# Hybrid layer: stick-breaking attention, Conformer convolution, gated output projection, RMS norms

A Trainium2 kernel in Tile, and a series of changes to it. Each change is traced through the code, then its result is given.

The kernel transposes x on the Tensor engine, splits it into high and low float32r parts, and forms the chunk 0 values in a manually ordered prologue of sixteen blocks while the RMS roots are computed. `norm` then rewrites `h_hi` and `h_lo` with the normalized activations, and the list `steps` streams weight blocks, most of them through the two-slot pools `raws`, `his` and `los` into three-product matmuls. Attention and the depthwise convolution run as background work between those units. The output projection combines seven block products built from sums of weight and activation blocks, and `finish` applies the post norm and adds the residual. Slot release and tracked reads and writes order the engines, with the Tensor engine, and in the prologue also the Vector and Scalar engines, held to code order.

## The reference

~~~python
import math
import jax, jax.numpy as jnp
from jax import lax
import numpy as np
D_MODEL = 2048
BATCH = 1
SEQ = 512
DEPTH = 1
D_MIX = D_MODEL
ATTN_WIDTH = D_MIX // 2
CONV_WIDTH = D_MIX - ATTN_WIDTH
HEAD_DIM = 128
N_ATTN_HEADS = ATTN_WIDTH // HEAD_DIM
CONV_KERNEL = 31
Q_BLOCK = 128
RMS_EPS = 1e-6
LN_EPS = 1e-5
IN_SPLITS = [ATTN_WIDTH, 2 * ATTN_WIDTH, 3 * ATTN_WIDTH, 4 * ATTN_WIDTH,
             4 * ATTN_WIDTH + CONV_WIDTH, 4 * ATTN_WIDTH + 2 * CONV_WIDTH]
D_IN = 4 * ATTN_WIDTH + 3 * CONV_WIDTH
kernel_name = "hybrid_stickbreak_conformer_layer"
def _rmsnorm(x, g):
    xf = x.astype(jnp.float32)
    y = xf * lax.rsqrt(jnp.mean(xf * xf, axis=-1, keepdims=True) + RMS_EPS)
    return (y * g.astype(jnp.float32)).astype(x.dtype)
def _layernorm(x, g, b):
    xf = x.astype(jnp.float32)
    mu = jnp.mean(xf, axis=-1, keepdims=True)
    var = jnp.mean(jnp.square(xf - mu), axis=-1, keepdims=True)
    y = (xf - mu) * lax.rsqrt(var + LN_EPS)
    return (y * g.astype(jnp.float32) + b.astype(jnp.float32)).astype(x.dtype)
def _stick_breaking_attention(q, k, v):
    B, S, H, D = q.shape
    n_blk = S // Q_BLOCK
    scale = 1.0 / math.sqrt(D)
    kh = k.transpose(0, 2, 1, 3)
    vh = v.transpose(0, 2, 1, 3)
    qb = q.reshape(B, n_blk, Q_BLOCK, H, D).transpose(1, 0, 3, 2, 4)
    starts = jnp.arange(n_blk, dtype=jnp.int32) * Q_BLOCK
    key_pos = jnp.arange(S, dtype=jnp.int32)
    def one_block(args):
        qblk, t0 = args
        z = jnp.einsum('bhqd,bhkd->bhqk', qblk, kh,
                       preferred_element_type=jnp.float32) * scale
        q_pos = t0 + jnp.arange(Q_BLOCK, dtype=jnp.int32)
        causal = key_pos[None, :] < q_pos[:, None]
        log_1m_beta = jnp.where(causal, -jax.nn.softplus(z), 0.0)
        suffix = lax.cumsum(log_1m_beta, axis=3, reverse=True) - log_1m_beta
        log_a = jax.nn.log_sigmoid(z) + suffix
        a = jnp.where(causal, jnp.exp(log_a), 0.0).astype(vh.dtype)
        o = jnp.einsum('bhqk,bhkd->bhqd', a, vh, preferred_element_type=jnp.float32)
        return o.astype(vh.dtype)
    out = lax.map(one_block, (qb, starts))
    return out.transpose(1, 0, 3, 2, 4).reshape(B, S, H * D)
def _conformer_conv(u, g_glu, conv_w, conv_b, ln_g, ln_b, w_pw2, b_pw2):
    h = u * jax.nn.sigmoid(g_glu)
    C = h.shape[-1]
    h = lax.conv_general_dilated(
        h, conv_w.astype(h.dtype), window_strides=(1,),
        padding=[(CONV_KERNEL - 1, 0)],
        dimension_numbers=('NWC', 'WIO', 'NWC'),
        feature_group_count=C) + conv_b
    h = _layernorm(h, ln_g, ln_b)
    h = jax.nn.silu(h)
    return h @ w_pw2 + b_pw2
def setup_inputs(seed: int = 0) -> dict:
    key = jax.random.key(seed)
    ks = jax.random.split(key, 11)
    x = jax.random.normal(ks[0], (BATCH, SEQ, D_MODEL), jnp.float32)
    g_pre = 1.0 + 0.02 * jax.random.normal(ks[1], (D_MODEL,), jnp.float32)
    w_in = jax.random.normal(ks[2], (D_MODEL, D_IN), jnp.float32) * D_MODEL ** -0.5
    conv_w = jax.random.normal(ks[3], (CONV_KERNEL, 1, CONV_WIDTH), jnp.float32) * CONV_KERNEL ** -0.5
    conv_b = 0.02 * jax.random.normal(ks[4], (CONV_WIDTH,), jnp.float32)
    ln_g = 1.0 + 0.02 * jax.random.normal(ks[5], (CONV_WIDTH,), jnp.float32)
    ln_b = 0.02 * jax.random.normal(ks[6], (CONV_WIDTH,), jnp.float32)
    w_pw2 = jax.random.normal(ks[7], (CONV_WIDTH, CONV_WIDTH), jnp.float32) * CONV_WIDTH ** -0.5
    b_pw2 = 0.02 * jax.random.normal(ks[8], (CONV_WIDTH,), jnp.float32)
    w_out = jax.random.normal(ks[9], (D_MIX, D_MODEL), jnp.float32) * D_MIX ** -0.5
    g_post = 1.0 + 0.02 * jax.random.normal(ks[10], (D_MODEL,), jnp.float32)
    return {"x": x, "g_pre": g_pre, "w_in": w_in, "conv_w": conv_w, "conv_b": conv_b,
            "ln_g": ln_g, "ln_b": ln_b, "w_pw2": w_pw2, "b_pw2": b_pw2,
            "w_out": w_out, "g_post": g_post}
def reference(x, g_pre, w_in, conv_w, conv_b, ln_g, ln_b, w_pw2, b_pw2, w_out, g_post):
    B, S, _ = x.shape
    for _layer in range(DEPTH):
        h = _rmsnorm(x, g_pre)
        proj = h @ w_in
        q, k, v, z_att, u, g_glu, z_conv = jnp.split(proj, IN_SPLITS, axis=-1)
        q = q.reshape(B, S, N_ATTN_HEADS, HEAD_DIM)
        k = k.reshape(B, S, N_ATTN_HEADS, HEAD_DIM)
        v = v.reshape(B, S, N_ATTN_HEADS, HEAD_DIM)
        y_att = _stick_breaking_attention(q, k, v) * jax.nn.silu(z_att)
        y_conv = _conformer_conv(u, g_glu, conv_w, conv_b, ln_g, ln_b,
                                 w_pw2, b_pw2) * jax.nn.silu(z_conv)
        y = jnp.concatenate([y_att, y_conv], axis=-1) @ w_out
        x = x + _rmsnorm(y, g_post)
    return x
_drawn_inputs = setup_inputs
def setup_inputs(seed=0):
    import zlib
    import numpy as np
    out = dict(_drawn_inputs(seed))
    spreads = {}
    factors = {'conv_b': 2.804, 'ln_g': 4.752, 'ln_b': 5.604, 'b_pw2': 3.722, 'g_post': 4.055}
    for name, (base, spread) in spreads.items():
        noise = np.random.default_rng([zlib.crc32(name.encode()), seed]).standard_normal(out[name].shape)
        drawn = base * np.exp(spread * noise) if base else spread * noise
        out[name] = __import__('jax').numpy.asarray(drawn.astype(out[name].dtype))
    for name, factor in factors.items():
        out[name] = (out[name] * factor).astype(out[name].dtype)
    return out
~~~

## The kernel

This version passes the check below.

~~~python
import math
from collections import deque
from contextlib import ExitStack, nullcontext
from functools import partial
import concourse.bass as bass
import concourse.tile as tile
from concourse import mybir
from concourse._compat import with_exitstack
from concourse.masks import make_identity
F32 = mybir.dt.float32
F32R = mybir.dt.float32r
AF = mybir.ActivationFunctionType
ALU = mybir.AluOpType
P = 128
S = 512
D = 2048
KT = D // P
NT = S // P
WID = 1024
CT = WID // P
NH = 8
TAPS = 31
RMS_EPS = 1e-6
LN_EPS = 1e-5
QK_SCALE = 1.0 / math.sqrt(128.0)
LN_EXP = "natural_log_exp_and_others"
C_Q, C_K, C_V, C_ZA, C_U, C_G, C_ZC = (i * WID for i in range(7))
Z_OFF = {3: 0, 2: 512, 0: 896, 1: 1024}
A_OFF = {0: 0, 1: 512, 3: 896, 2: 1024}
ZW = 1280
SOFTMAX_TICKS, SPLIT_TICKS = 4, 2
LATER = 300
SUMS_FROM = 8
@with_exitstack
def hybrid_layer(
    ctx: ExitStack,
    tc: tile.TileContext,
    x: bass.AP,
    g_pre: bass.AP,
    w_in: bass.AP,
    conv_w: bass.AP,
    conv_b: bass.AP,
    ln_g: bass.AP,
    ln_b: bass.AP,
    w_pw2: bass.AP,
    b_pw2: bass.AP,
    w_out: bass.AP,
    g_post: bass.AP,
    out: bass.AP,
):
    nc = tc.nc
    xf = x.flatten_outer_dims()
    of = out.flatten_outer_dims()
    const = ctx.enter_context(tc.tile_pool(name="const", bufs=1))
    act8 = ctx.enter_context(tc.tile_pool(name="act8", bufs=8))
    raws = ctx.enter_context(tc.tile_pool(name="raws", bufs=2))
    his = ctx.enter_context(tc.tile_pool(name="his", bufs=2))
    los = ctx.enter_context(tc.tile_pool(name="los", bufs=2))
    t2p = ctx.enter_context(tc.tile_pool(name="t2p", bufs=32))
    small = ctx.enter_context(tc.tile_pool(name="small", bufs=4))
    dram = ctx.enter_context(tc.tile_pool(name="dram", bufs=1, space=bass.MemoryType.DRAM))
    mmp = ctx.enter_context(tc.tile_pool(name="mmp", bufs=4, space=bass.MemoryType.PSUM))
    start = ExitStack()
    trp = start.enter_context(tc.tile_pool(name="trp", bufs=4, space=bass.MemoryType.PSUM))
    early = start.enter_context(tc.tile_pool(name="early", bufs=1))
    att = ExitStack()
    def t2(name, dt=F32):
        return t2p.tile([P, S], dt, tag="t2", name=name)
    def late(name, dt=F32):
        return late_pool.tile([P, S], dt, tag="late", name=name)
    def mm(name):
        return mmp.tile([P, S], F32, tag="mm", name=name)
    def f32(ap):
        return ap.bitcast(F32)
    def split(hi, lo, src, scale=None):
        if scale is None:
            nc.scalar.activation(hi, src, AF.Copy)
            nc.vector.tensor_tensor(out=lo, in0=src, in1=f32(hi), op=ALU.subtract)
        else:
            nc.scalar.activation(hi, src, AF.Copy, scale=scale)
            nc.vector.scalar_tensor_tensor(
                out=lo, in0=src, scalar=scale, in1=f32(hi), op0=ALU.mult, op1=ALU.subtract
            )
    def rsqrt_table(y, v):
        nc.scalar.activation(y, v, AF.Ln)
        nc.scalar.activation(y, y, AF.Exp, scale=-0.5)
    def rsqrt_step(y, v, t):
        if v.shape[1] == 1:
            nc.vector.scalar_tensor_tensor(
                out=t, in0=y, scalar=v, in1=y, op0=ALU.mult, op1=ALU.mult
            )
        else:
            nc.vector.tensor_tensor(out=t, in0=y, in1=y, op=ALU.mult)
            nc.vector.tensor_tensor(out=t, in0=t, in1=v, op=ALU.mult)
        nc.vector.tensor_scalar(out=t, in0=t, scalar1=-0.5, scalar2=1.5, op0=ALU.mult, op1=ALU.add)
        nc.vector.tensor_tensor(out=y, in0=y, in1=t, op=ALU.mult)
    def rsqrt(y, v, t):
        rsqrt_table(y, v)
        rsqrt_step(y, v, t)
    nc.scalar.preload_act_table_set(LN_EXP)
    ident = const.tile([P, P], F32, name="ident")
    make_identity(nc, ident)
    mean_f = const.tile([P, 1], F32, name="mean_f")
    nc.gpsimd.memset(mean_f, 1.0 / WID)
    mean_w = const.tile([P, P], F32R, name="mean_w")
    nc.gpsimd.tensor_copy(mean_w, mean_f.to_broadcast([P, P]))
    xts = [[t2(f"x{m}_{j}") for j in range(4)] for m in range(NT)]
    def load_x(m, j):
        nc.sync.dma_start(xts[m][j], xf[m * P : (m + 1) * P, j * S : (j + 1) * S])
    h_hi = [act8.tile([P, 4, S], F32R, tag="act", name=f"h_hi{j}") for j in range(4)]
    h_lo = [act8.tile([P, 4, S], F32R, tag="act", name=f"h_lo{j}") for j in range(4)]
    g_rows = early.tile([KT, P], F32, name="g_rows")
    g_col = const.tile([P, KT], F32, name="g_col")
    def turn_g():
        ps = trp.tile([P, S], F32, tag="tr", name="g_ps")
        nc.tensor.transpose(ps[:, :KT], g_rows, ident[:KT, :KT])
        nc.vector.tensor_copy(g_col, ps[:, :KT])
    NV = TAPS + 4
    V_CB, V_LG, V_LB, V_PB = TAPS, TAPS + 1, TAPS + 2, TAPS + 3
    vec = const.tile([P, CT, NV], F32, name="vec")
    rows = early.tile([NV, WID], F32, name="rows")
    def load_vectors():
        nc.sync.dma_start(rows[0:TAPS, :], conv_w.rearrange("k o c -> (k o) c"))
        for i, src in ((V_CB, conv_b), (V_LG, ln_g), (V_LB, ln_b), (V_PB, b_pw2)):
            nc.sync.dma_start(rows[i : i + 1, :], src[None, :])
    def turn_vectors():
        ps = trp.tile([P, S], F32, tag="tr", name="vec_ps")
        for c in range(CT):
            nc.tensor.transpose(
                ps[:, c * NV : (c + 1) * NV], rows[:, c * P : (c + 1) * P], ident[:NV, :NV],
            )
        nc.vector.tensor_copy(
            vec, ps[:, : CT * NV].rearrange("p (c v) -> p c v", v=NV)
        )
    sums = [small.tile([P, 4], F32, tag="ss", name=f"ss{m}") for m in range(NT)]
    def square(m, j, eng=None):
        junk = t2(f"junk{m}_{j}")
        total = sums[m][:, j : j + 1]
        if eng is None:
            nc.scalar.activation(junk, xts[m][j], AF.Square, accum_out=total)
        else:
            eng.tensor_tensor_reduce(
                out=junk, in0=xts[m][j], in1=xts[m][j], scale=1.0, scalar=0.0,
                op0=ALU.mult, op1=ALU.add, accum_out=total,
            )
    roots = {}
    def root_table(m):
        v = small.tile([P, 1], F32, tag="v", name=f"v{m}")
        y = small.tile([P, 1], F32, tag="y", name=f"y{m}")
        nc.vector.reduce_sum(out=v, in_=sums[m], axis=mybir.AxisListType.X)
        nc.vector.tensor_scalar(
            out=v, in0=v, scalar1=1.0 / D, scalar2=RMS_EPS, op0=ALU.mult, op1=ALU.add
        )
        rsqrt_table(y, v)
        roots[m] = y, v
    def root(m):
        y, v = roots[m]
        rsqrt_step(y, v, small.tile([P, 1], F32, tag="t", name=f"t{m}"))
        return y
    whole = {}
    def turn_x(m, j):
        ps = trp.tile([P, S], F32, tag="tr", name=f"xT{m}_{j}")
        for i in range(4):
            cs = slice(i * P, (i + 1) * P)
            nc.tensor.transpose(ps[:, cs], xts[m][j][:, cs], ident)
        if m == 0:
            whole[j] = early.tile([P, 4, S], F32, tag="whole", bufs=3, name=f"xw{j}")
        src = ps.rearrange("p (i t) -> p i t", i=4)
        ms = slice(m * P, (m + 1) * P)
        hi, lo = h_hi[j][:, :, ms], h_lo[j][:, :, ms]
        nc.scalar.activation(hi, src, AF.Copy)
        return (
            lambda: nc.vector.tensor_tensor(out=lo, in0=src, in1=f32(hi), op=ALU.subtract),
            lambda: nc.scalar.copy(whole[j][:, :, ms], src),
        )
    rbc = []
    def broadcast_roots():
        ps = trp.tile([P, S], F32, tag="tr", name="r_ps")
        for m in range(NT):
            wide = t2(f"rw{m}")[:, :P]
            nc.vector.tensor_copy(wide, roots[m][0].to_broadcast([P, P]))
            nc.tensor.transpose(ps[:, m * P : (m + 1) * P], wide, ident)
        rbc.append(t2("rbc"))
        nc.scalar.copy(rbc[0], ps)
    def norm(k):
        x = whole[k // 4][:, k % 4, :]
        nc.vector.scalar_tensor_tensor(
            out=x, in0=x, scalar=g_col[:, k : k + 1], in1=rbc[0], op0=ALU.mult, op1=ALU.mult
        )
        split(h_hi[k // 4][:, k % 4, :], h_lo[k // 4][:, k % 4, :], x)
    floor = [0]
    def stream(src, kn, name, ahead=2000):
        ahead = min(ahead, tc.cur_priority - floor[0])
        with tc.high_priority(offset=ahead) if ahead > 0 else nullcontext():
            raw, hi, lo = fetch(src, kn, name)
            split(hi, lo, raw)
        return hi, lo
    def fetch(src, kn, name):
        n = src.shape[1]
        raw = raws.tile([P, kn, n], F32, tag="raw", name=f"r_{name}")
        hi = his.tile([P, kn, n], F32R, tag="hi", name=f"h_{name}")
        lo = los.tile([P, kn, n], F32R, tag="lo", name=f"l_{name}")
        nc.sync.dma_start(raw, src.rearrange("(k p) c -> p k c", p=P))
        return raw, hi, lo
    steps = []
    latest = [None]
    class Step:
        def __init__(self, load, units):
            self.load, self.units = load, units
    def mm3(ps, w, a, first, last):
        (wh, wl), (ah, al) = w, a
        nc.tensor.matmul(ps, wh, ah, start=first, stop=False)
        nc.tensor.matmul(ps, wh, al, start=False, stop=False)
        latest[0] = nc.tensor.matmul(ps, wl, ah, start=False, stop=last).ins
    def h_at(k, lo=0, hi=S):
        return h_hi[k // 4][:, k % 4, lo:hi], h_lo[k // 4][:, k % 4, lo:hi]
    def pair(c0, post, name):
        ps = {}
        def unit(half, i):
            def go(w):
                hi, lo = w
                if half == 0:
                    ps[i] = mm(f"{name}_{i}")
                cs = slice(i * P, (i + 1) * P)
                for k in range(8):
                    mm3(
                        ps[i], (hi[:, k, cs], lo[:, k, cs]), h_at(half * 8 + k),
                        half == 0 and k == 0, half == 1 and k == 7,
                    )
                if half == 1:
                    post(i, ps[i])
            return go
        for half in range(2):
            src = w_in[half * 1024 : (half + 1) * 1024, c0 : c0 + 256]
            steps.append(Step(
                lambda src=src, half=half: stream(src, 8, f"{name}{half}"),
                [unit(half, 0), unit(half, 1)],
            ))
    bgq = deque()
    sig, conv = {}, {}
    def post_g(c):
        def post(i, ps):
            sig[c + i] = t2(f"sig{c + i}")
            nc.scalar.activation(sig[c + i], ps, AF.Sigmoid)
        return post
    def post_u(c):
        def post(i, ps):
            ct = c + i
            hg = hgp.tile([P, TAPS - 1 + S], F32, tag="hg", name=f"hg{ct}")
            nc.gpsimd.memset(hg[:, : TAPS - 1], 0.0)
            nc.vector.tensor_tensor(out=hg[:, TAPS - 1 :], in0=ps, in1=sig.pop(ct), op=ALU.mult)
            acc = t2(f"acc{ct}")
            conv[ct] = acc
            bgq.append(lambda: nc.vector.tensor_scalar(
                out=acc, in0=hg[:, 0:S], scalar1=vec[:, ct, 0:1],
                scalar2=vec[:, ct, V_CB : V_CB + 1], op0=ALU.mult, op1=ALU.add,
            ))
            for j in range(1, TAPS):
                bgq.append(lambda j=j: nc.vector.scalar_tensor_tensor(
                    out=acc, in0=hg[:, j : j + S], scalar=vec[:, ct, j : j + 1], in1=acc,
                    op0=ALU.mult, op1=ALU.add,
                ))
            bgq.append(lambda: add_to_sum(ct))
        return post
    s_hi, s_lo = {}, {}
    ln_sums = {}
    def add_to_sum(c):
        if c == 1:
            ln_sums[0] = t2("ln_sum")
            nc.gpsimd.tensor_tensor(out=ln_sums[0], in0=conv[0], in1=conv[1], op=ALU.add)
        elif c > 1:
            nc.gpsimd.tensor_tensor(out=ln_sums[0], in0=ln_sums[0], in1=conv[c], op=ALU.add)
    def mean_of(src, name):
        hi, lo = late(f"{name}_hi", F32R), late(f"{name}_lo", F32R)
        split(hi, lo, src)
        ps = op2.tile([P, S], F32, tag="o2", name=f"ln_{name}")
        nc.tensor.matmul(ps, mean_w, hi, start=True, stop=False)
        nc.tensor.matmul(ps, mean_w, lo, start=False, stop=True)
        return ps
    def layer_norm():
        mu = mean_of(ln_sums[0], "mu")
        yield
        sqs = [late(f"ln_sq{c}") for c in range(CT)]
        for c in range(CT):
            nc.vector.tensor_tensor(out=conv[c], in0=conv[c], in1=mu, op=ALU.subtract)
            nc.scalar.activation(sqs[c], conv[c], AF.Square)
            if c >= 2:
                eng = nc.gpsimd if c % 2 == 0 else nc.vector
                eng.tensor_tensor(out=sqs[c % 2], in0=sqs[c % 2], in1=sqs[c], op=ALU.add)
            yield
        nc.vector.tensor_tensor(out=sqs[0], in0=sqs[0], in1=sqs[1], op=ALU.add)
        var = mean_of(sqs[0], "var")
        v, y, t = late("ln_v"), late("ln_y"), late("ln_t")
        nc.vector.tensor_scalar_add(v, var, LN_EPS)
        tc.keep_in_program_order(nc.scalar.preload_act_table_set(LN_EXP))
        rsqrt(y, v, t)
        yield
        for c in range(CT):
            nc.vector.tensor_tensor(out=conv[c], in0=conv[c], in1=y, op=ALU.mult)
            nc.scalar.activation(
                conv[c], conv[c], AF.Silu, scale=vec[:, c, V_LG : V_LG + 1],
                bias=vec[:, c, V_LB : V_LB + 1],
            )
            yield
        for c in range(CT):
            s_hi[c], s_lo[c] = late(f"s_hi{c}", F32R), t2(f"s_lo{c}", F32R)
            split(s_hi[c], s_lo[c], conv[c])
            yield
    v_hi, v_lo, q_parts, k_parts, o_raw = {}, {}, {}, {}, {}
    heads_ready, ticks = deque(), [0]
    def v_src(chunk, kg):
        return w_in[kg * S : (kg + 1) * S, C_V + chunk * S : C_V + (chunk + 1) * S]
    def v_load(chunk, kg):
        return stream(v_src(chunk, kg), 4, f"v{chunk}{kg}")
    def v_block(chunk, kg, m, ps, w):
        hi, lo = w
        for i in range(4):
            k = kg * 4 + i
            ah, al = h_at(k, m * P, (m + 1) * P)
            first, last = k == 0, k == KT - 1
            nc.tensor.matmul(ps, ah, hi[:, i, :], start=first, stop=False)
            nc.tensor.matmul(ps, ah, lo[:, i, :], start=False, stop=False)
            nc.tensor.matmul(ps, al, hi[:, i, :], start=False, stop=last)
        if kg == 3:
            a, b = t2(f"v_hi{chunk}_{m}", F32R), t2(f"v_lo{chunk}_{m}", F32R)
            v_hi[chunk, m], v_lo[chunk, m] = a, b
            split(a, b, ps, scale=roots[m][0] if chunk == 0 else None)
    def values(chunk):
        ps = {}
        def unit(kg, ms):
            def go(w):
                for m in ms:
                    if kg == 0:
                        ps[m] = mm(f"v{chunk}_{m}")
                    v_block(chunk, kg, m, ps[m], w)
            return go
        for kg in range(4):
            steps.append(Step(
                lambda kg=kg: v_load(chunk, kg), [unit(kg, (0, 1)), unit(kg, (2, 3))]
            ))
    def post_q(h):
        def post(i, ps):
            a, b = t2(f"q_hi{h + i}", F32R), t2(f"q_lo{h + i}", F32R)
            q_parts[h + i] = a, b
            split(a, b, ps, scale=QK_SCALE)
        return post
    def post_k(h):
        def post(i, ps):
            a, b = t2(f"k_hi{h + i}", F32R), t2(f"k_lo{h + i}", F32R)
            k_parts[h + i] = a, b
            split(a, b, ps)
            heads_ready.append((h + i, ticks[0] + 2))
        return post
    def keep_past(t):
        for b in range(NT):
            o = Z_OFF[b] + b * P
            blk = t[:, o : o + P]
            nc.gpsimd.affine_select(
                out=blk, in_=blk, compare_op=ALU.is_gt, fill=0.0, base=0,
                pattern=[[-1, P]], channel_multiplier=1,
            )
    def attend(h):
        (qh, ql), (kh, kl) = q_parts.pop(h), k_parts.pop(h)
        chunk, hs = h // 4, slice((h % 4) * P, (h % 4 + 1) * P)
        z = zp.tile([P, 3 * S], F32, tag="z", name=f"z{h}")
        for b in (3, 2, 0, 1):
            w = (b + 1) * P
            ts = slice(b * P, (b + 1) * P)
            mm3(z[:, Z_OFF[b] : Z_OFF[b] + w], (qh[:, ts], ql[:, ts]), (kh[:, :w], kl[:, :w]),
                True, True)
        t1 = attp.tile([P, ZW], F32, tag="t1", name=f"t1_{h}")
        t3 = attp.tile([P, ZW], F32, tag="t3", name=f"t3_{h}")
        zz = z[:, :ZW]
        tc.keep_in_program_order(nc.scalar.preload_act_table_set(LN_EXP))
        nc.scalar.activation(t1, zz, AF.Abs)
        nc.scalar.activation(t1, t1, AF.Exp, scale=-1.0)
        nc.scalar.activation(t1, t1, AF.Ln, bias=1.0)
        nc.vector.scalar_tensor_tensor(
            out=t1, in0=zz, scalar=0.0, in1=t1, op0=ALU.max, op1=ALU.add
        )
        keep_past(t1)
        for b in range(NT):
            sl = slice(Z_OFF[b], Z_OFF[b] + (b + 1) * P)
            src = t1[:, sl][:, ::-1]
            nc.vector.tensor_tensor_scan(
                out=t3[:, sl][:, ::-1], data0=src, data1=src, initial=0.0,
                op0=ALU.add, op1=ALU.bypass,
            )
        nc.vector.tensor_tensor(out=t3, in0=zz, in1=t3, op=ALU.subtract)
        nc.scalar.activation(t3, t3, AF.Exp)
        keep_past(t3)
        yield
        aps = zp.tile([P, 3 * S], F32, tag="z", name=f"aT{h}")
        for sb in range(NT):
            for b in range(sb, NT):
                o = A_OFF[sb] + (b - sb) * P
                i = Z_OFF[b] + sb * P
                nc.tensor.transpose(aps[:, o : o + P], t3[:, i : i + P], ident)
        ah = attp.tile([P, ZW], F32R, tag="ah", name=f"ah{h}")
        al = attp.tile([P, ZW], F32R, tag="al", name=f"al{h}")
        split(ah, al, aps[:, :ZW])
        yield
        o_ps = op.tile([P, S], F32, tag="o", name=f"o_ps{h}")
        for sb in range(NT):
            w = (NT - sb) * P
            asl = slice(A_OFF[sb], A_OFF[sb] + w)
            mm3(o_ps[:, sb * P :], (v_hi[chunk, sb][:, hs], v_lo[chunk, sb][:, hs]),
                (ah[:, asl], al[:, asl]), sb == 0, sb == NT - 1)
        o_raw[h] = t2(f"o{h}")
        nc.scalar.copy(o_raw[h], o_ps)
        yield
    def attention():
        while True:
            while not heads_ready or ticks[0] < heads_ready[0][1]:
                yield
            h = heads_ready.popleft()[0]
            stages = attend(h)
            for wait in (SOFTMAX_TICKS, SPLIT_TICKS, 0):
                next(stages)
                for _ in range(wait):
                    yield
    def post_za(h):
        def post(i, ps):
            sz = t2(f"sz{h + i}")
            nc.scalar.activation(sz, ps, AF.Silu)
            o = o_raw[h + i]
            nc.gpsimd.tensor_tensor(out=o, in0=o, in1=sz, op=ALU.mult)
        return post
    szc = {}
    def post_zc(c):
        def post(i, ps):
            szc[c + i] = t2(f"szc{c + i}")
            nc.scalar.activation(szc[c + i], ps, AF.Silu)
        return post
    def pointwise(t):
        def unit(i):
            def go(w):
                hi, lo = w
                c = 2 * t + i
                ps = mm(f"pw{c}")
                cs = slice(i * P, (i + 1) * P)
                for k in range(CT):
                    mm3(ps, (hi[:, k, cs], lo[:, k, cs]), (s_hi[k], s_lo[k]), k == 0, k == CT - 1)
                yc = szc[c]
                nc.vector.scalar_tensor_tensor(
                    out=yc, in0=ps, scalar=vec[:, c, V_PB : V_PB + 1], in1=yc,
                    op0=ALU.add, op1=ALU.mult,
                )
            return go
        src = w_pw2[:, t * 256 : (t + 1) * 256]
        steps.append(Step(lambda: stream(src, 8, f"pw{t}"), [unit(0), unit(1)]))
    HT = S // 2
    form = {}
    partial_form = []
    def y_raw(k, half):
        t = o_raw[k] if k < CT else szc[k - CT]
        return t[:, half * HT : (half + 1) * HT]
    def make_form(q):
        hi = act8.tile([P, CT, HT], F32R, tag="act", name=f"f_hi{q}")
        lo = act8.tile([P, CT, HT], F32R, tag="act", name=f"f_lo{q}")
        form[q] = hi, lo
        tt = nc.vector.tensor_tensor
        plain = {1: (0, 0), 2: (CT, 0), 4: (CT, 1)}
        if q in plain:
            k0, half = plain[q]
            for k in range(CT):
                split(hi[:, k], lo[:, k], y_raw(k0 + k, half))
            return
        if q in (5, 7):
            partial_form[:] = [
                t2(f"form{q}_{j}").rearrange("p (i t) -> p i t", i=2) for j in range(4)
            ]
        for k in range(CT):
            f = partial_form[k // 2][:, k % 2]
            if q == 5:
                tt(out=f, in0=y_raw(k, 1), in1=y_raw(CT + k, 1), op=ALU.subtract)
            elif q == 6:
                tt(out=f, in0=f, in1=y_raw(k, 0), op=ALU.subtract)
            elif q == 3:
                tt(out=f, in0=f, in1=y_raw(CT + k, 0), op=ALU.add)
            else:
                tt(out=f, in0=y_raw(k, 0), in1=y_raw(k, 1), op=ALU.subtract)
            if k % 2:
                j = k // 2
                split(hi[:, k - 1 : k + 1], lo[:, k - 1 : k + 1], partial_form[j])
    yg, xr, gp = {}, {}, {}
    ssy = const.tile([P, NT, 4], F32, name="ssy")
    def load_final():
        for e in range(4):
            gp[e] = fin.tile([P, S], F32, tag="gp", bufs=4, name=f"gp{e}")
            nc.sync.dma_start(gp[e], g_post[e * S : (e + 1) * S].partition_broadcast(P))
    def load_residual(m):
        xr[m] = act8.tile([P, 4, S], F32, tag="act", name=f"xr{m}")
        nc.sync.dma_start(xr[m], xf[m * P : (m + 1) * P, :].rearrange("t (e c) -> t e c", e=4))
    SUMS = ((5, (0, 0), (0, 1)), (6, 5, (1, 1)), (4, 6, (1, 0)), (7, (0, 1), (1, 1)))
    PLAIN = {1: (0, 0), 3: (1, 1), 2: (1, 0)}
    ORDER = (1, 5, 6, 3, 2, 7, 4)
    w_sum = {}
    sumq = deque()
    def w_block(r, c, p, kg):
        rows = slice((r * 2 + kg) * S, (r * 2 + kg + 1) * S)
        cols = slice((2 * p + c) * S, (2 * p + c + 1) * S)
        return w_out[rows, cols].rearrange("(k p) c -> p k c", p=P)
    def plan_sums():
        for q, base, more in SUMS:
            for accumulate in (False, True):
                for p in range(2):
                    for kg in range(2):
                        def go(q=q, base=base, more=more, accumulate=accumulate, p=p, kg=kg):
                            if accumulate:
                                return nc.gpsimd.dma_start(
                                    w_sum[q, p, kg], w_block(*more, p, kg), accum_op=ALU.add
                                )
                            w_sum[q, p, kg] = dram.tile([P, 4, S], F32, name=f"ws{q}{p}{kg}")
                            return nc.gpsimd.dma_start(
                                w_sum[q, p, kg],
                                w_sum[base, p, kg] if isinstance(base, int)
                                else w_block(*base, p, kg),
                            )
                        sumq.append(go)
    plan_sums()
    turn = [0]
    def parts(name):
        turn[0] += 1
        if turn[0] % 3 == 0:
            return (
                fin.tile([P, 4, S], F32R, tag="hi", bufs=1, name=f"h_{name}"),
                fin.tile([P, 4, S], F32R, tag="lo", bufs=1, name=f"l_{name}"),
            )
        return (
            his.tile([P, 4, S], F32R, tag="hi", name=f"h_{name}"),
            los.tile([P, 4, S], F32R, tag="lo", name=f"l_{name}"),
        )
    def load_w(q, p, kg):
        name = f"w{q}{p}{kg}"
        n = ORDER.index(q)
        if (p, kg) == (1, 0) and n + 1 < len(ORDER):
            make_form(ORDER[n + 1])
        ahead = min(2000, tc.cur_priority - floor[0])
        with tc.high_priority(offset=ahead):
            raw = raws.tile([P, 4, S], F32, tag="raw", name=f"r_{name}")
            nc.sync.dma_start(raw, w_block(*PLAIN[q], p, kg) if q in PLAIN else w_sum[q, p, kg])
            hi, lo = parts(name)
            split(hi, lo, raw)
        return hi, lo
    banks = {}
    def keep(tag, m, e, name):
        yg[m, e] = t2(f"{name}{m}_{e}")
        return yg[m, e]
    def square_sum(m, e, src):
        junk = fin.tile([P, S], F32, tag="junk", bufs=1, name=f"jy{m}_{e}")
        nc.scalar.activation(junk, src, AF.Square, accum_out=ssy[:, m, e : e + 1])
    def product_done(q, p, i):
        m1, m2 = i, 2 + i
        a, b = banks.get(("a", p, i)), banks.get(("b", p, i))
        tt = nc.vector.tensor_tensor
        if q == 1:
            nc.scalar.copy(keep("s1", m1, 2 * p, "s1_"), a)
        elif q == 5:
            nc.scalar.copy(keep("t5", m2, 2 * p + 1, "t5_"), b)
        elif q == 6:
            nc.scalar.copy(keep("r", m1, 2 * p + 1, "r_"), a)
        elif q == 3:
            c12 = yg[m1, 2 * p + 1]
            tt(out=c12, in0=b, in1=c12, op=ALU.subtract)
            done(m1, 2 * p + 1)
        elif q == 2:
            c11 = yg[m1, 2 * p]
            tt(out=c11, in0=banks["c", p, i], in1=c11, op=ALU.add)
            done(m1, 2 * p)
        elif q == 7:
            c22 = yg[m2, 2 * p + 1]
            tt(out=c22, in0=c22, in1=a, op=ALU.subtract)
            done(m2, 2 * p + 1)
        else:
            e = 2 * p
            c21 = keep("c21", m2, e, "c21_")
            square_sum(m2, e, a)
            scaled = partial(nc.vector.tensor_tensor, out=c21, in0=a, in1=gp[e], op=ALU.mult)
            if p == 0:
                scaled()
                sum_most(m2)
                finish(m1, 2, lambda: None)
            else:
                with tc.manual_schedule(engines={mybir.EngineType.DVE}):
                    finish(m2, 2, scaled)
            return
        if q == 2 and p == 1:
            sum_most(m1)
    def done(m, e):
        square_sum(m, e, yg[m, e])
        nc.vector.tensor_tensor(out=yg[m, e], in0=yg[m, e], in1=gp[e], op=ALU.mult)
    def bank(q, p, i):
        which = {1: "a", 6: "a", 7: "a", 4: "a", 5: "b", 3: "b", 2: "c"}[q]
        if q in (1, 2, 5):
            pool, tag = (mmp, "mm") if q == 1 else (op2, "o2")
            banks[which, p, i] = pool.tile([P, S], F32, tag=tag, name=f"{which}{p}{i}")
        return banks[which, p, i]
    def product(q):
        first, last = q in (1, 2, 5), q in (4, 2, 3)
        def run(w, p, kg, i):
            if kg == 0:
                bank(q, p, i)
            ps = bank_of(q, p, i)
            hi, lo = w
            fh, fl = form[q]
            for k in range(4):
                kk = kg * 4 + k
                ts = slice(i * P, (i + 1) * P)
                st, en = first and kk == 0, kk == CT - 1
                nc.tensor.matmul(ps, fh[:, kk, ts], hi[:, k, :], start=st, stop=False, skip_group_check=True)
                nc.tensor.matmul(ps, fh[:, kk, ts], lo[:, k, :], start=False, stop=False, skip_group_check=True)
                nc.tensor.matmul(ps, fl[:, kk, ts], hi[:, k, :], start=False, stop=en, skip_group_check=True)
            if kg == 1:
                product_done(q, p, i)
            elif q == ORDER[0] and (p, i) == (0, 0):
                tc.keep_in_program_order(nc.scalar.preload_act_table_set(LN_EXP))
        def bank_of(q, p, i):
            which = {1: "a", 6: "a", 7: "a", 4: "a", 5: "b", 3: "b", 2: "c"}[q]
            return banks[which, p, i]
        held = []
        for p in range(2):
            for kg in range(2):
                if q == 4 and p == 1:
                    if kg == 0:
                        units = [lambda w: held.append(w)]
                    else:
                        def half(i):
                            def go(w):
                                run(held[0], 1, 0, i)
                                run(w, 1, 1, i)
                            return go
                        units = [half(0), half(1)]
                else:
                    units = [
                        lambda w, p=p, kg=kg, i=i: run(w, p, kg, i) for i in range(2)
                    ]
                if q == 4 and (p, kg) in ((0, 0), (0, 1)):
                    rest = units[1]
                    units[1] = lambda w, rest=rest, kg=kg: (rest(w), load_residual(2 * kg), load_residual(2 * kg + 1))
                steps.append(Step(lambda q=q, p=p, kg=kg: load_w(q, p, kg), units))
    most = {}
    def sum_most(m):
        v = const.tile([P, 1], F32, name=f"fv{m}")
        nc.vector.tensor_tensor(out=v, in0=ssy[:, m, 0:1], in1=ssy[:, m, 1:2], op=ALU.add)
        nc.vector.tensor_tensor(out=v, in0=v, in1=ssy[:, m, 3:4], op=ALU.add)
        nc.vector.tensor_scalar(
            out=v, in0=v, scalar1=1.0 / D, scalar2=RMS_EPS, op0=ALU.mult, op1=ALU.add
        )
        most[m] = v
    def finish(m, left, scaled):
        v = most[m]
        y = small.tile([P, 1], F32, tag="y", name=f"fy{m}")
        t = small.tile([P, 1], F32, tag="t", name=f"ft{m}")
        nc.vector.scalar_tensor_tensor(
            out=v, in0=ssy[:, m, left : left + 1], scalar=1.0 / D, in1=v, op0=ALU.mult, op1=ALU.add
        )
        scaled()
        rsqrt(y, v, t)
        for e in range(4):
            o = xr[m][:, e, :]
            if e == 1 or e == 3 and m < 3:
                nc.scalar.mul(yg[m, e], yg[m, e], y)
                nc.gpsimd.tensor_tensor(out=o, in0=yg[m, e], in1=o, op=ALU.add)
            else:
                nc.vector.scalar_tensor_tensor(
                    out=o, in0=yg[m, e], scalar=y, in1=o, op0=ALU.mult, op1=ALU.add
                )
            nc.sync.dma_start(of[m * P : (m + 1) * P, e * S : (e + 1) * S], o)
    def heads(t):
        pair(C_Q + t * 256, post_q(2 * t), f"q{t}")
        pair(C_K + t * 256, post_k(2 * t), f"k{t}")
    def gates_a(t):
        pair(C_ZA + t * 256, post_za(2 * t), f"za{t}")
    def gates_c(t):
        pair(C_ZC + t * 256, post_zc(2 * t), f"zc{t}")
    def conv_in(t):
        pair(C_G + t * 256, post_g(2 * t), f"g{t}")
        pair(C_U + t * 256, post_u(2 * t), f"u{t}")
    conv_in(0)
    heads(0)
    conv_in(1)
    heads(1)
    values(1)
    conv_in(2)
    heads(2)
    conv_in(3)
    heads(3)
    gates_a(0)
    gates_a(1)
    gates_c(0)
    gates_a(2)
    n_norm = len(steps)
    gates_c(1)
    gates_c(2)
    gates_c(3)
    gates_a(3)
    n_in = len(steps)
    for t in range(4):
        pointwise(t)
    n_pw = len(steps)
    for q in ORDER:
        product(q)
    ctx.enter_context(tc.manual_schedule(engines={mybir.EngineType.PE}))
    ps0 = [mm(f"v0_{m}") for m in range(NT)]
    with tc.manual_schedule(engines={mybir.EngineType.DVE, mybir.EngineType.Activation}):
        w0 = {}
        def load_w0(kg, eng=nc.sync):
            raw, hi, lo = (
                raws.tile([P, 4, S], F32, tag="raw", name=f"r_v0{kg}"),
                his.tile([P, 4, S], F32R, tag="hi", name=f"h_v0{kg}"),
                los.tile([P, 4, S], F32R, tag="lo", name=f"l_v0{kg}"),
            )
            w0[kg] = raw, hi, lo
            if kg == 0:
                for i in range(4):
                    eng.dma_start(raw[:, i], v_src(0, 0)[i * P : (i + 1) * P, :])
            else:
                eng.dma_start(raw, v_src(0, kg).rearrange("(k p) c -> p k c", p=P))
        def part(kg, i):
            raw, hi, lo = w0[kg]
            k = kg * 4 + i
            split(hi[:, i], lo[:, i], raw[:, i], g_col[:, k : k + 1])
        nc.sync.dma_start(g_rows, g_pre.rearrange("(k p) -> k p", p=P))
        load_x(0, 0)
        load_w0(0, nc.scalar)
        for m in range(1, NT):
            load_x(m, 0)
        for m in range(NT):
            load_x(m, 1)
        load_w0(1)
        for m in range(NT):
            load_x(m, 2)
        for m in range(NT):
            load_x(m, 3)
        floor[0] = tc.cur_priority
        turn_g()
        blocks = [(kg, m) for kg in range(4) for m in range(NT)]
        squares = {}
        for n, (j, m) in enumerate((j, m) for j in range(4) for m in range(NT)):
            squares.setdefault(n * 3 // 8, []).append((m, j, nc.vector if n % 2 else None))
        def turn_block(n):
            if n < len(blocks):
                kg, m = blocks[n]
                return turn_x(m, kg)
            return ()
        for f in turn_block(0):
            f()
        for i in range(4):
            part(0, i)
        for f in turn_block(1):
            f()
        normed = 0
        for n, (kg, m) in enumerate(blocks):
            rest = turn_block(n + 2)
            v_block(0, kg, m, ps0[m], w0[kg][1:])
            for f in rest:
                f()
            if kg < 3:
                if m == 0 and kg > 0:
                    load_w0(kg + 1)
                part(kg + 1, m)
            for sq in squares.get(n, ()):
                square(*sq)
            if n == 6:
                for other in range(NT):
                    root_table(other)
                for other in range(NT):
                    root(other)
                broadcast_roots()
            if n > 6:
                for _ in range((0,0,0,0,0,0,0,1,1,2,1,1,1,2,2,2)[n]):
                    norm(normed)
                    normed += 1
        while normed < KT:
            norm(normed)
            normed += 1
    load_vectors()
    turn_vectors()
    start.close()
    zp = att.enter_context(tc.tile_pool(name="zp", bufs=1, space=bass.MemoryType.PSUM))
    op = att.enter_context(tc.tile_pool(name="op", bufs=1, space=bass.MemoryType.PSUM))
    attp = att.enter_context(tc.tile_pool(name="attp", bufs=1))
    hgp = att.enter_context(tc.tile_pool(name="hgp", bufs=2))
    heads_run = attention()
    def background(count, later):
        for _ in range(count):
            if bgq:
                tc.cur_priority += later
                bgq.popleft()()
                tc.cur_priority -= later
    loaded = {0: steps[0].load()}
    for n, step in enumerate(steps):
        if n == n_norm:
            att.close()
            op2 = ctx.enter_context(
                tc.tile_pool(name="op2", bufs=4, space=bass.MemoryType.PSUM)
            )
            late_stack = ExitStack()
            late_pool = late_stack.enter_context(tc.tile_pool(name="late", bufs=11))
            ln = layer_norm()
            bgq.extend([lambda: next(ln, None)] * (3 * CT + 3))
        if n == n_pw - 1:
            make_form(ORDER[0])
        if n == n_pw:
            late_stack.close()
            fin = ctx.enter_context(tc.tile_pool(name="fin", bufs=1))
            load_final()
        if n >= SUMS_FROM and sumq:
            tc.add_manual_dep(
                sumq.popleft()().ins, latest[0].name,
                mybir.DependencyInfo(mybir.DependencyClass.Sync, mybir.DependencyReason.DATA),
                reason="not before its step",
            )
        if n + 1 < len(steps):
            loaded[n + 1] = steps[n + 1].load()
        w = loaded.pop(n)
        for unit in step.units:
            unit(w)
            if n < n_norm:
                ticks[0] += 1
                next(heads_run)
                background(4, LATER)
            else:
                background(2, 0)
_INS = ["x", "g_pre", "w_in", "conv_w", "conv_b", "ln_g", "ln_b", "w_pw2", "b_pw2", "w_out", "g_post"]
_OUTS = [((1, 512, 2048), "float32")]
def kernel(**inputs):
    import numpy as _np
    import concourse.bacc as _bacc
    import concourse.tile as _tile
    from concourse import mybir as _mybir
    from concourse.bass_utils import run_bass_kernel_spmd as _run
    nc = _bacc.Bacc("TRN2", target_bir_lowering=False, num_devices=1)
    arrays, args = {}, []
    for name in _INS:
        a = _np.ascontiguousarray(inputs[name])
        arrays[f"in_{name}_dram"] = a
        args.append(nc.dram_tensor(f"in_{name}_dram", a.shape, _mybir.dt.from_np(a.dtype), kind="ExternalInput").ap())
    for i, (shape, dtype) in enumerate(_OUTS):
        dt = _mybir.dt.from_np(_np.dtype(dtype))
        args.append(nc.dram_tensor(f"out_{i}_dram", shape, dt, kind="ExternalOutput").ap())
    with _tile.TileContext(nc) as tc:
        hybrid_layer(tc, *args)
    r = _run(nc, [arrays], core_ids=[0])
    got = tuple(r.results[0][f"out_{i}_dram"] for i in range(len(_OUTS)))
    return got[0]
~~~

## The check

Each version is built for the chip and then run in the instruction-level simulator with its race detector on. The run must end, and the outputs must be finite and agree with the reference within bounds. A version can fail by a data race (a PSUM bank conflict among them), a semaphore race, a deadlock, NaN or inf, wrong values, a read of memory that it has not written, or a refusal by the build. The simulator fills memory that was never written with NaN and refuses most reads of bytes that still belong to an earlier tile. Tile gives a tile its slot at its first write; tiles of one tag take their slots in the order in which the code first writes them, while other ready work may be reordered; a deadlock over slots is found when the kernel is built.

## Change 1, to the kernel above

~~~diff
--- before.py
+++ after.py
@@ -169,10 +169,8 @@
         ms = slice(m * P, (m + 1) * P)
         hi, lo = h_hi[j][:, :, ms], h_lo[j][:, :, ms]
         nc.scalar.activation(hi, src, AF.Copy)
-        return (
-            lambda: nc.vector.tensor_tensor(out=lo, in0=src, in1=f32(hi), op=ALU.subtract),
-            lambda: nc.scalar.copy(whole[j][:, :, ms], src),
-        )
+        nc.scalar.copy(whole[j][:, :, ms], src)
+        nc.vector.tensor_tensor(out=lo, in0=src, in1=f32(hi), op=ALU.subtract)
     rbc = []
     def broadcast_roots():
         ps = trp.tile([P, S], F32, tag="tr", name="r_ps")
@@ -742,24 +740,22 @@
         def turn_block(n):
             if n < len(blocks):
                 kg, m = blocks[n]
-                return turn_x(m, kg)
-            return ()
-        for f in turn_block(0):
-            f()
+                turn_x(m, kg)
+        turn_block(0)
         for i in range(4):
             part(0, i)
-        for f in turn_block(1):
-            f()
+        turn_block(1)
         normed = 0
         for n, (kg, m) in enumerate(blocks):
-            rest = turn_block(n + 2)
+            if n == 6 + 2:
+                broadcast_roots()
+            turn_block(n + 2)
             v_block(0, kg, m, ps0[m], w0[kg][1:])
-            for f in rest:
-                f()
             if kg < 3:
                 if m == 0 and kg > 0:
                     load_w0(kg + 1)
-                part(kg + 1, m)
+                for i in ((0,), (1, 2), (3,), ())[m]:
+                    part(kg + 1, i)
             for sq in squares.get(n, ()):
                 square(*sq)
             if n == 6:
@@ -767,11 +763,9 @@
                     root_table(other)
                 for other in range(NT):
                     root(other)
-                broadcast_roots()
-            if n > 6:
-                for _ in range((0,0,0,0,0,0,0,1,1,2,1,1,1,2,2,2)[n]):
-                    norm(normed)
-                    normed += 1
+            for _ in range((0, 0, 0, 0, 0, 0, 0, 0, 2, 2, 1, 1, 1, 2, 2, 2)[n]):
+                norm(normed)
+                normed += 1
         while normed < KT:
             norm(normed)
             normed += 1
~~~

The change makes `turn_x` issue its `whole` copy and `lo` subtract at once, moves `broadcast_roots` to the start of block 8, and respaces the `part` and `norm` calls. Two things are to be checked: whether all four norms reading `whole[0]` precede the first write of `whole[3]` in engine order, and whether each `part` of `w0[kg + 1]` precedes the `v_block` that reads it.

`turn_x(0, j)` is the first writer of `whole[j]`, a tag with `bufs=3`, so `whole[3]` takes the slot of `whole[0]`. Block 12 is `(3, 0)`, and `turn_block(n + 2)` reaches it at n = 10, ahead of that pass's norms. The new tuple gives 2 norms at n = 8 and 2 at n = 9. `norm(0)` to `norm(3)`, each with its whole `split`, therefore stand ahead of `nc.scalar.copy(whole[j][:, :, ms], src)` on both engines, and nothing they need lies behind that copy. `broadcast_roots` at the start of n = 8 writes `rbc[0]` before `norm(0)` reads it.

`((0,), (1, 2), (3,), ())[m]` issues slices 0, then 1 and 2, then 3 at m = 0, 1, 2. The first reader is `v_block` of kg + 1 at the following m = 0, so all four slices precede it. `load_w0(1)` precedes the loop, and `load_w0(kg + 1)` precedes `part(kg + 1, 0)` for kg = 1 and 2. The `hi` slot that kg + 1 takes then was last read by the block just before. Both orders hold.

Verdict: it passes the check.

Result: the version passed the check.

## Change 2, to the kernel above

~~~diff
--- before.py
+++ after.py
@@ -177,7 +177,7 @@
     def broadcast_roots():
         ps = trp.tile([P, S], F32, tag="tr", name="r_ps")
         for m in range(NT):
-            wide = t2(f"rw{m}")[:, :P]
+            wide = early.tile([P, P], F32, tag="wide", bufs=2, name=f"rw{m}")
             nc.vector.tensor_copy(wide, roots[m][0].to_broadcast([P, P]))
             nc.tensor.transpose(ps[:, m * P : (m + 1) * P], wide, ident)
         rbc.append(t2("rbc"))
~~~

The change takes the `wide` tiles of `broadcast_roots` from a two-slot tag in `early` instead of from `t2p`. Two things are to be checked: whether `early` with the added slots fits in SBUF beside the other pools open then, and whether each reuse of a `wide` slot waits on a transpose that can run by then.

`early` holds `g_rows` at 512 bytes per partition, `rows` at 1024 × 4 = 4 KiB and three `whole` slots of 8 KiB, which makes 28.5 KiB. Two `wide` slots of 512 bytes raise it to 29.5 KiB.

Beside it `act8` takes 8 × 8 = 64 KiB, `raws`, `his` and `los` take 16 KiB each, and `t2p` still takes 32 × 2 = 64 KiB, since its `bufs=32` is unchanged. `small` has four tags of four slots padded to 32 bytes, 512 bytes. `const` needs at least 2304 bytes for `ident`, `mean_f`, `mean_w`, `g_col`, `vec` and `ssy`. That is 178.75 KiB. The Trainium skill's page "SBUF — State Buffer" leaves 224 − 16 = 208 KiB per partition, so at most 29.25 KiB remain, short of 29.5.

For the reuse, `rw2` waits only on the transpose of `rw0`, which follows its own `tensor_copy` and stands earlier in Tensor order, so no wait closes there. The space decides: `early` cannot be placed and the build refuses the kernel.

Verdict: the build refuses it.

Result: the version was refused by the build.

~~~text
ValueError: Not enough space for pool "early" with 29.5 kb per partition, max_allocated=0 in MemoryType.SB. There was 28.96875 kb per partition left
  Pool allocated at kernel.py:65
  line 844, in kernel: hybrid_layer(tc, *args)
~~~

## Change 3, to the kernel above

~~~diff
--- before.py
+++ after.py
@@ -768,8 +768,8 @@
                 for other in range(NT):
                     root(other)
                 broadcast_roots()
-            if n > 6:
-                for _ in range((0,0,0,0,0,0,0,1,1,2,1,1,1,2,2,2)[n]):
+            if n > 8:
+                for _ in range(1 + (n >= 13)):
                     norm(normed)
                     normed += 1
         while normed < KT:
~~~

The change starts the `norm` calls at block 9, one per block and then two per block from block 13 on. Two things are to be checked: whether every `norm` that reads `whole[0]` comes before the first write of `whole[3]` in the manual order, and whether each `norm` overwrites its `h_hi` and `h_lo` slice only after the `v_block` calls that read it.

`whole` has `bufs=3`, and its fourth tile, `whole[3]`, is first written by the `nc.scalar.copy` that `turn_x(0, 3)` returns. Block 12 is turned at n = 10, and the copy runs in `for f in rest:` there, before that pass's norms. The slot must come from `whole[0]`, whose readers are `norm(0)` to `norm(3)`. With `if n > 8:` and `range(1 + (n >= 13))`, only `norm(0)` has been issued by the end of n = 9.

The Scalar engine is in manual order. Its copy waits for a slot, and three of three are held by `whole[0]`, `whole[1]` and `whole[2]`. `whole[0]` is released only after `norm(1)`, `norm(2)` and `norm(3)` have read it, and each of them has an `AF.Copy` activation in `split` behind that copy on the same engine. The copy waits for them and they wait for the copy.

The `h_hi` order holds: `norm(0)` at n = 9 follows blocks 0 to 3, `norm(4)` at 13 follows blocks 4 to 7, and `norm(8)` at 15 follows blocks 8 to 11. The `whole` circle remains, and the prologue deadlocks.

Verdict: it deadlocks.

Result: the version deadlocked.

~~~text
DeadlockException: Deadlock detected!
Tile xw3_519 (needed by I-534, InstTensorCopy from kernel.py::174) is waiting for a slot of tag 'whole' of pool 'early' (bufs=3); all of that tag's slots are held by xw0_174, xw1_255, xw2_368.
Tile r_u00_776 (needed by I-779, InstDMACopy from kernel.py::203) is waiting for a slot of tag 'raw' of pool 'raws' (bufs=2); all of that tag's slots are held by r_g01_720, r_v03_483.
Tile h_g01_721 (needed by I-724, InstActivation from kernel.py::77) is waiting for a slot of tag 'hi' of pool 'his' (bufs=2); all of that tag's slots are held by h_g00_715, h_v03_484.
If the tiles on a line above must be live at the same time, raise bufs= for their tag or give some of them another tag.
  line 843, in kernel: with _tile.TileContext(nc) as tc:
~~~

## Change 4, on top of change 1

~~~diff
--- before.py
+++ after.py
@@ -185,7 +185,9 @@
         nc.vector.scalar_tensor_tensor(
             out=x, in0=x, scalar=g_col[:, k : k + 1], in1=rbc[0], op0=ALU.mult, op1=ALU.mult
         )
-        split(h_hi[k // 4][:, k % 4, :], h_lo[k // 4][:, k % 4, :], x)
+        hi, lo = h_hi[k // 4][:, k % 4, :], h_lo[k // 4][:, k % 4, :]
+        nc.scalar.activation(hi, x, AF.Copy)
+        return lambda: nc.vector.tensor_tensor(out=lo, in0=x, in1=f32(hi), op=ALU.subtract)
     floor = [0]
     def stream(src, kn, name, ahead=2000):
         ahead = min(ahead, tc.cur_priority - floor[0])
@@ -745,7 +747,11 @@
         for i in range(4):
             part(0, i)
         turn_block(1)
-        normed = 0
+        normed = []
+        def norm_next():
+            normed.append(norm(len(normed)))
+            if len(normed) > 1:
+                normed[-2]()
         for n, (kg, m) in enumerate(blocks):
             if n == 6 + 2:
                 broadcast_roots()
@@ -763,12 +769,11 @@
                     root_table(other)
                 for other in range(NT):
                     root(other)
-            for _ in range((0, 0, 0, 0, 0, 0, 0, 0, 2, 2, 1, 1, 1, 2, 2, 2)[n]):
-                norm(normed)
-                normed += 1
-        while normed < KT:
-            norm(normed)
-            normed += 1
+            for _ in range((0, 0, 0, 0, 0, 0, 0, 0, 2, 3, 0, 1, 2, 1, 1, 2)[n]):
+                norm_next()
+        while len(normed) < KT:
+            norm_next()
+        normed[-1]()
     load_vectors()
     turn_vectors()
     start.close()
~~~

The change has `norm` return its `lo` subtract, which `norm_next` issues after the next norm's first half, and respaces the norms over the blocks. Two things are to be checked: whether the deferred subtract of the last norm on `whole[0]` is issued before `whole[3]` is first written, and whether every `h_lo` slice is written exactly once and before `h_at` readers need it.

`norm_next` appends norm k and then calls `normed[-2]()`, so the subtract of norm k − 1 follows the first half of norm k. The tuple gives 2 norms at n = 8 and 3 at n = 9. Norms 0 to 4 are then issued, and with them the subtracts of 0 to 3. `whole[3]` is first written at n = 10 by `turn_x(0, 3)`, at the start of the pass. The last reader of `whole[0]`, the subtract of norm 3, is ahead of it in Vector order, and its `hi` is ahead in Scalar order. `norm(4)` reads `whole[1]`, complete since n = 5, so the early fifth norm reads finished data.

Each appended entry is called once when its successor arrives, and `normed[-1]()` after the `while` calls entry 15, so all sixteen `h_lo` slices get one normalized write. The tuple sums to 12. Norms 0 to 3 follow blocks 0 to 3, norms 4 to 7 run from n = 9 to 12 after block 7, norms 8 to 11 from n = 13 after block 11, and 12 to 15 after the loop. The `h_at` calls in `steps` are traced later still, so both places hold.

Verdict: it passes the check.

Result: the version passed the check.

## Change 5, to the kernel above

~~~diff
--- before.py
+++ after.py
@@ -134,7 +134,7 @@
         )
     sums = [small.tile([P, 4], F32, tag="ss", name=f"ss{m}") for m in range(NT)]
     def square(m, j, eng=None):
-        junk = t2(f"junk{m}_{j}")
+        junk = early.tile([P, S], F32, tag="junk", bufs=2, name=f"junk{m}_{j}")
         total = sums[m][:, j : j + 1]
         if eng is None:
             nc.scalar.activation(junk, xts[m][j], AF.Square, accum_out=total)
~~~

The change gives the `junk` outputs of `square` a two-slot tag in `early` in place of `t2p` tiles. Two things are to be checked: whether `early` with the two added tiles still fits in the SBUF left by the other open pools, and whether squares alternating between the Scalar and Vector engines can share two slots without a cyclic wait.

A `junk` tile is `[P, S]` in F32, 512 × 4 = 2 KiB per partition, and `bufs=2` makes 4 KiB. `early` already holds `g_rows` at 0.5 KiB, `rows` at 4 KiB and three `whole` slots of 8 KiB, together 28.5 KiB, so it now asks for 32.5 KiB.

The pools open with it are fixed by their own `bufs`: `act8` 64 KiB, `raws`, `his` and `los` 48 KiB together, and `t2p` 64 KiB whether or not `junk` uses it. `small` adds 512 bytes and `const` at least 2304 bytes, 178.75 KiB in all. The Trainium skill's page "SBUF — State Buffer" gives 224 KiB less 16 KiB of descriptor scratch, 208 KiB. At most 29.25 KiB are left for 32.5.

The sharing itself is sound: even squares go to the Scalar engine and odd ones to the Vector engine through `nc.vector if n % 2 else None`. With two slots each later square reuses the slot of a square earlier in code order, and that square is the only access to its `junk` tile. The shortage of more than 3 KiB is what stops the build.

Verdict: the build refuses it.

Result: the version was refused by the build.

~~~text
ValueError: Not enough space for pool "early" with 32.5 kb per partition, max_allocated=0 in MemoryType.SB. There was 28.96875 kb per partition left
  Pool allocated at kernel.py:65
  line 844, in kernel: hybrid_layer(tc, *args)
~~~

## Change 6, to the kernel above

~~~diff
--- before.py
+++ after.py
@@ -738,7 +738,7 @@
         blocks = [(kg, m) for kg in range(4) for m in range(NT)]
         squares = {}
         for n, (j, m) in enumerate((j, m) for j in range(4) for m in range(NT)):
-            squares.setdefault(n * 3 // 8, []).append((m, j, nc.vector if n % 2 else None))
+            squares.setdefault(n // 2, []).append((m, j, nc.vector if n % 2 else None))
         def turn_block(n):
             if n < len(blocks):
                 kg, m = blocks[n]
~~~

The change spreads the sixteen `square` calls two per block instead of by `n * 3 // 8`. Two things are to be checked: whether every column of `sums` is written before `root_table` reduces it at block 6, and whether the `xts` and `junk` tiles are released in time for the `t2` tiles that `broadcast_roots` takes.

The enumeration runs j outside m, so entry n is `square(m, j)` with n = 4j + m. Under `n // 2`, entries 12 and 13, which are `square(0, 3)` and `square(1, 3)`, fall in block 6. Entries 14 and 15, `square(2, 3)` and `square(3, 3)`, fall in block 7. The calls to `root_table` stand in block 6, after that block's squares. `nc.vector.reduce_sum(out=v, in_=sums[m], ...)` reads all four columns. For m = 0 and 1 all are written. For m = 2 column 3 has no earlier writer; `square(2, 3)` is traced later and can only wait behind this read. `sums[3]` has the same gap, but the loop meets m = 2 first.

The slots are in order: by block 6 `t2p` has given 16 x tiles and 14 `junk` tiles, and the four `rw` tiles and `rbc` make 35 against 32. The three reuses need only early `junk` tiles, whose single access is a square already ahead.

The reduction of `sums[2]` reads unwritten bytes. A chip would sum stale ones into the root of tokens 256 to 383, so the fault is real there too.

Verdict: it reads memory that it has not written, or goes out of bounds.

Result: the version read memory that it had not written, or went out of bounds.

~~~text
RuntimeError: Attempt to read data for sbuf tensor ss2_127 (id: 39) accessed memory that's partially uninitialized
~~~

## Change 7, on top of change 4

~~~diff
--- before.py
+++ after.py
@@ -769,7 +769,7 @@
                     root_table(other)
                 for other in range(NT):
                     root(other)
-            for _ in range((0, 0, 0, 0, 0, 0, 0, 0, 2, 3, 0, 1, 2, 1, 1, 2)[n]):
+            for _ in range((0, 0, 0, 0, 0, 0, 0, 0, 2, 2, 1, 1, 1, 2, 2, 2)[n]):
                 norm_next()
         while len(normed) < KT:
             norm_next()
~~~

The change respaces the `norm_next` calls, with two instead of three at block 9 and different counts at later blocks. Two things are to be checked: whether the deferred `lo` subtract of the last norm on `whole[0]` can run before the copy into `whole[3]` needs its slot, and whether each norm follows the last `v_block` reading its `h_hi` slice.

`norm_next` issues the subtract that norm k returns only after norm k + 1 is appended. The tuple gives 2 norms at n = 8 and 2 at n = 9, so when n = 10 begins norms 0 to 3 are issued, but only the subtracts of 0, 1 and 2. `turn_block(n + 2)` then runs `turn_x(0, 3)`, whose `nc.scalar.copy(whole[j][:, :, ms], src)` first writes `whole[3]`. All three `whole` slots are held, and `whole[0]` is still to be read by the subtract of norm 3.

The Scalar engine stops at that copy. Behind it at n = 10, where kg = 2 and m = 2, stands the activation of `part(3, 3)`. The Vector half of `part(3, 3)` needs that `hi`, and behind it in Vector order come norm 4 and then the subtract of norm 3. Copy, slot of `whole[0]`, subtract of norm 3, Vector `part(3, 3)`, Scalar `part(3, 3)`, copy: the circle closes.

The `h_hi` order holds, with norms 0 to 3 after block 3, norm 4 at n = 10 after block 7, norm 8 at 13 after block 11 and norm 12 after the `v_block` of n = 15. The prologue deadlocks on `whole`.

Verdict: it deadlocks.

Result: the version deadlocked.

~~~text
DeadlockException: Deadlock detected!
Tile xw3_529 (needed by I-531, InstTensorCopy from kernel.py::172) is waiting for a slot of tag 'whole' of pool 'early' (bufs=3); all of that tag's slots are held by xw0_174, xw1_257, xw2_370.
Tile r_u00_776 (needed by I-779, InstDMACopy from kernel.py::203) is waiting for a slot of tag 'raw' of pool 'raws' (bufs=2); all of that tag's slots are held by r_g01_720, r_v03_483.
Tile h_g01_721 (needed by I-724, InstActivation from kernel.py::77) is waiting for a slot of tag 'hi' of pool 'his' (bufs=2); all of that tag's slots are held by h_g00_715, h_v03_484.
If the tiles on a line above must be live at the same time, raise bufs= for their tag or give some of them another tag.
  line 842, in kernel: with _tile.TileContext(nc) as tc:
~~~
